# A change to a kernel

A Trainium2 kernel in raw Bass. Each change is traced through the code before it is run; then its result is given, and at the end why.

## The inputs

From the reference program:

~~~python
D_MODEL = 1024
BATCH = 1
SEQ = 256
DEPTH = 2
GRID_W = 64
N_MEM = 256
EPS = 1e-6
POOL_WIDTH = D_MODEL // 2
POOL_GROUPS = 4
POOL_GROUP_W = POOL_WIDTH // POOL_GROUPS
POOL_WINDOWS = (2, 4, 8, 16)
MLA_HEADS = 8
MLA_NOPE = 64
MLA_ROPE = 32
MLA_V = 64
MLA_QK = MLA_NOPE + MLA_ROPE
Q_LORA = D_MODEL // 4
KV_LORA = D_MODEL // 8
ROPE_THETA = 10000.0
Q_BLOCK = 128
W_IN_EVEN = POOL_WIDTH + Q_LORA + KV_LORA + MLA_ROPE
MIX_EVEN = POOL_WIDTH + MLA_HEADS * MLA_V
NA_HEADS = 16
NA_HEAD_DIM = 64
NA_KH = 8
NA_KW = 16
NA_WIDTH = NA_HEADS * NA_HEAD_DIM
MEM_HEADS = 4
MEM_HEAD_DIM = D_MODEL // MEM_HEADS
D_FF = 4 * D_MODEL
N_A = DEPTH // 2
N_B = DEPTH - N_A
D_FF_2 = 2816
D_RNN = 1280
N_GATE_BLOCKS = 5
GATE_BW = D_RNN // N_GATE_BLOCKS
CONV_WIDTH = 4
LRU_C = 8.0
N_HEADS = 16
HEAD_DIM = D_MODEL // N_HEADS
DILATION_PAIRS = ((128, 1), (512, 4), (2048, 16))
N_GROUPS = len(DILATION_PAIRS)
DEEPNORM_ALPHA = float((2 * DEPTH) ** 0.25)
LN_EPS = 1e-5
NEG_INF = -1e30
def setup_inputs(seed=0):
    out = dict(first_inputs(seed))
    for name, value in second_inputs(seed + 1).items():
        if name != "x":
            out[name + "_2"] = value
    return out
def setup_inputs(seed=0):
    import zlib
    import numpy as np
    out = dict(_drawn_inputs(seed))
    spreads = {}
    factors = {'mix_norm_g': 3.968,
     'xattn_norm_g': 8.0,
     'mem_q_g': 8.0,
     'mem_tok_norm_g': 8.0,
     'mem_k_g': 8.0,
     'pool_scale': 4.604,
     'q_lora_g': 8.0,
     'kv_lora_g': 8.0,
     'mla_q_g': 8.0,
     'mla_k_g': 8.0,
     'na_q_g': 8.0,
     'na_k_g': 8.0,
     'na_rpb': 5.233,
     'rg_conv_b_2': 5.529,
     'rg_gate_b_2': 45.699}
    for name, (base, spread) in spreads.items():
        noise = np.random.default_rng([zlib.crc32(name.encode()), seed]).standard_normal(out[name].shape)
        drawn = base * np.exp(spread * noise) if base else spread * noise
        out[name] = __import__('jax').numpy.asarray(drawn.astype(out[name].dtype))
    for name, factor in factors.items():
        out[name] = (out[name] * factor).astype(out[name].dtype)
    return out
~~~

## The kernel

This version passes the check below. Parts that the changes do not touch are left out, as marked.

~~~python
from contextlib import ExitStack
import numpy as np
import concourse.bass as bass
from concourse import mybir
F32 = mybir.dt.float32
F32R = mybir.dt.float32r
ALU = mybir.AluOpType
ACT = mybir.ActivationFunctionType
AX = mybir.AxisListType
P = 128
S = 256
D = 1024
# ... lines 13 to 16 left out
NA_HEADS = 16
# ... lines 18 to 22 left out
FC = 2816 // P
RC = 1280 // P
# ... lines 25 to 33 left out
RING = 4
# ... lines 35 to 39 left out
STREAM = [("mem_k", 8, 1024, 8), ("mem_v", 8, 1024, 4), ("in_t", 4, 1024, 4), ("in_pool", 4, 1024, 2),
# ... lines 41 to 66 left out
UNIT0 = starts(STREAM)
ACC0 = starts(STREAM, 3)
UNITS = {row[0]: row[1] for row in STREAM}
CHUNKS = {row[0]: row[3] for row in STREAM}
# ... lines 71 to 81 left out
PAIR0 = {"na": 0}
# ... lines 83 to 98 left out
class Pos:
    def __init__(self, base, i=0, per=0):
        self.base, self.i, self.per = base, i, per
    def __call__(self, k=0):
        if isinstance(self.i, int):
            return self.base + k + self.i * self.per
        return self.i * self.per + (self.base + k)
    def shift(self, k):
        return Pos(self.base + k, self.i, self.per)
    def slot(self):
        return self.base % RING
    def laps(self):
        return Pos(self.base // RING + 1, self.i, self.per // RING)()
# ... lines 112 to 126 left out
def build(nc, dram, out):
    ctx = ExitStack()
    with ctx:
# ... lines 130 to 141 left out
        act_both = sb("act_both", [P, FC, 2, S], F32R)
        act_hi, act_lo = act_both[:, :, 0, :], act_both[:, :, 1, :]
        big = sb("big", [P, 40, S])
# ... lines 145 to 148 left out
        pt = ctx.enter_context(nc.psum_tensor("pt", [P, 8, 512], F32))
        def chunks(t, k, n):
            return t[:, k:k + n, :].rearrange("p k s -> p (k s)")
# ... lines 152 to 198 left out
        eps, lneps = tiny[:, 0:1], tiny[:, 1:2]
# ... lines 200 to 204 left out
        warm = tiny[:, 58:59]
# ... lines 206 to 240 left out
        def gain(name, k=0, n=1, rows=P):
            return par[0:rows, PCOL[name] + k:PCOL[name] + k + n]
# ... lines 243 to 270 left out
        acc_free = sem("acc_free")
# ... lines 272 to 292 left out
        vec_normed = sem("vec_normed")
# ... lines 294 to 303 left out
        biased = sem("biased")
# ... lines 305 to 355 left out
        def _(sp):
# ... lines 357 to 363 left out
            for name, n, width, _ in STREAM:
                size = 4 if n % 4 == 0 else n
                for k, i in turns(sp, n, size, first=1):
                    for j in range(size):
                        u = Pos(UNIT0[name] + k + j, i, size)
# ... lines 369 to 378 left out
                        if name == "na_q" and k + j == 0:
                            at = CCOL["namask"]
                            for r in range(GRID_H):
                                sp.dma_start(na_mask[32 * r:32 * r + 32].rearrange("p (t c) -> p t c", t=2),
                                             dram["consts"][0:GRID_W, at:at + GRID_W].rearrange("(t p) c -> p t c", t=2)
                                             ).then_inc(mask_landed, 16)
                        if name == "na_k" and k + j < 7:
                            heads = [k + j]
                        elif name == "out_o" and k + j == 7:
                            heads = range(7, NA_HEADS)
                        else:
                            heads = []
                        for h in heads:
                            if h >= 4:
                                sp.wait_ge(bias_masked, h - 3)
                            for r in range(GRID_H):
# ... lines 395 to 408 left out
        def _(pe):
# ... lines 410 to 413 left out
            def halves(b, lhs_hi, lhs_lo, both, start, stop):
                nc.tensor.matmul(pt[:, b, :], lhs_hi, both.rearrange("p t s -> p (t s)"), start=start, stop=False)
                return nc.tensor.matmul(pt[:, b, 0:S], lhs_lo, both[:, 0, :], start=False, stop=stop)
            def abreast(name, wait_src, kq, wide, step, last, begin=0):
                pe.wait_ge(*wait_src(kq))
                w = slice(kq * P, kq * P + P)
                for j in range(begin, wide):
                    u = UNIT0[name] + j
                    if kq == 0:
                        pe.wait_ge(lo_split, u + 1)
                    mm = step(j, w_hi[:, u % RING, w], w_lo[:, u % RING, w], kq, kq == 0, last)
                    if last:
                        mm.then_inc(unit_used, 1)
            def first_high(name, source, apart):
                wide = range(3)
# ... lines 429 to 431 left out
                for j in wide:
                    pe.wait_ge(lo_split, UNIT0[name] + j + 1)
                    nc.tensor.matmul(pt[:, j, 0:S], w_hi[:, (UNIT0[name] + j) % RING, w], in_hi[:, 0, :],
                                     start=True, stop=False)
                for j in wide:
                    nc.tensor.matmul(pt[:, j, 0:S], w_lo[:, (UNIT0[name] + j) % RING, w], in_hi[:, 0, :],
                                     start=False, stop=False)
                pe.wait_ge(in_ready, IN0[source] + 1)
                for j in wide:
# ... lines 441 to 447 stand in the diff
                kpu = kc // upm
                def step(m, b, hi, lo, k, start, stop):
                    if whole:
                        return halves(b, hi, lo, in_both[:, k], start, stop)
                    if src is acts and m < m_n - 1 and not shift:
                        return halves(b, hi, lo, act_both[:, first_k + k], start, stop)
                    s_hi, s_lo = src
                    return three(pt[:, b, 0:S], hi, lo, s_hi[:, first_k + k, :], s_lo[:, first_k + k, :], start, stop)
                if m0 and not follows and not begun:
                    pe.wait_ge(acc_free, m0 - pending)
                done = 0
                if upm == 1 and wait_src:
                    if follows:
                        pe.wait_ge(acc_free, m0 - nb + wide)
# ... lines 462 to 468 stand in the diff
                        after()
                    done = wide
                size = nb if m_n % nb == 0 else m_n
                for k, i in turns(pe, m_n, size, first=1, last=1):
                    for j in range(size):
# ... lines 474 to 480 stand in the diff
                            u = Pos(u0 + (k + j) * upm + h, i, size * upm)
                            pe.wait_ge(lo_split, u(1))
                            for kk in range(kpu):
                                kq = h * kpu + kk
                                if k + j == 0 and wait_src:
                                    pe.wait_ge(*wait_src(kq))
                                w = slice(kk * P, kk * P + P)
                                mm = step(k + j, b, w_hi[:, u.slot(), w], w_lo[:, u.slot(), w], kq, kq == 0,
                                          kq == kc - 1 and not (shift and k + j > FIRST_MEAN))
                            if shift and k + j > FIRST_MEAN:
                                mm = nc.tensor.matmul(pt[:, b, 0:S], *shift, start=False, stop=True)
# ... lines 492 to 496 left out
            def from_act(name, count=lambda k: k + 1):
                return lambda k: (act_ready, ACT0[name] + count(k))
            def project_tokens(name, within=None):
                u0, halves = UNIT0[name], CHUNKS[name] // 2
                for n in range(halves):
                    pe.wait_ge(acc_free, ACC0[name] + 2 * n - 2)
                    for q in range(4):
                        u = u0 + 4 * n + q
                        pe.wait_ge(lo_split, u + 1)
                        for kk in range(2):
                            k = 2 * q + kk
                            w = slice(kk * 512, kk * 512 + 512)
                            for t in range(2):
                                ts = slice(t * P, t * P + P)
                                o = pt[:, 2 * n + t, :]
                                nc.tensor.matmul(o, in_hi[:, k, ts], w_hi[:, u % RING, w],
                                                 start=(k == 0), stop=False)
                                nc.tensor.matmul(o, in_lo[:, k, ts], w_hi[:, u % RING, w],
                                                 start=False, stop=False)
                                mm = nc.tensor.matmul(o, in_hi[:, k, ts], w_lo[:, u % RING, w],
                                                      start=False, stop=(k == DC - 1))
                        mm.then_inc(unit_used, 1)
                        if within:
                            within(4 * n + q)
# ... lines 521 to 559 left out
            def spread_pair(i, bank):
                for c in range(2):
                    at = 2 * i + c
                    mm = nc.tensor.matmul(pt[:, bank, c * S:c * S + S], heads_wide[:, at * P:at * P + P], all_rstd,
                                          start=True, stop=True)
                mm.then_inc(spread, 1)
# ... lines 566 to 609 left out
            ins, acts = (in_hi, in_lo), (act_hi, act_lo)
# ... lines 611 to 622 left out
            def kr_turn():
                pe.wait_ge(acc_free, ACC0["in_t"] + 4)
# ... lines 625 to 661 left out
            pe.wait_ge(acc_free, ACC0["in_pool"] + 2)
# ... lines 663 to 768 left out
            def memory_attention(l):
# ... lines 770 to 785 left out
                def score(h):
                    pe.wait_ge(acc_free, ACC0[f"mq{l}"] + 5 + h)
# ... lines 788 to 792 left out
                project(f"mo{l}", 8, acts, from_act(f"mem{l}", lambda k: k // 2 + 1))
            def mlp(l):
                for h in range(2):
                    project(f"ff1_{l}{h}", 8, ins, from_in(f"ff{l}") if h == 0 else None,
                            after=(lambda: stats(f"ff{l}")) if h == 0 else None, follows=True, whole=True)
                    project(f"ff2_{l}{h}", 16, acts, from_act(f"ff1_{l}{h}"), follows=True)
            memory_attention(0)
            mlp(0)
            project("na_q", 8, ins, from_in("mix1"), after=lambda: stats("mix1"),
# ... lines 802 to 831 stand in the diff
                    for h in (2 * p, 2 * p + 1):
                        keys = half(h, 8).rearrange("p (r c) -> p r c", r=GRID_H)[:, :, NA_FROM[t]:NA_FROM[t] + NA_COLS]
                        mm = nc.tensor.matmul(pt[:, NA_BANK[h % 4], t * S:t * S + NA_KEYS], half(h, 0)[:, t * P:t * P + P],
                                              keys, start=True, stop=True)
                        if t == 1:
                            mm.then_inc(scores_ready, 1)
# ... lines 838 to 846 left out
            def na_value(p):
                v = chunks(big, 16, 8)
                pe.wait_ge(turned_copied, h_na + 2 * p + 2)
                pe.wait_ge(act_ready, ACT0["na"] + p - 1)
                for kt in range(2):
                    for c in range(2):
                        at = kt * 1024 + (2 * p + c) * 64
# ... lines 854 to 870 stand in the diff
                for t in range(2):
                    mm = nc.tensor.matmul(pt[:, bank + t, 0:1], src[:, t * P:t * P + P], ones[:, 0:1],
                                          start=start, stop=not start)
                return mm
# ... lines 875 to 879 left out
            def into_layer_norm(name, kc, wait_src, n, first_k=0, wide=2, begun=0):
                def each(m):
                    if m.base == FIRST_MEAN - 1:
                        pe.wait_ge(first_sum, (FIRST_MEAN - 1) * (n + 1))
                        nc.tensor.matmul(pt[:, 4, 0:S], minus_mean if kc <= RC else ones, mean_sum, start=True, stop=True
                                         ).then_inc(mean_ready, 1)
                project(name, kc, acts, wait_src, each=each, first_k=first_k, follows=kc > 8,
                        shift=(minus_mean, mean_sum) if kc <= RC else None, wide=wide, begun=begun)
# ... lines 888 to 900 left out
            def swiglu(l, f, source, n):
                project(f"fi{l}{f}", 8, ins, from_in(source) if source else None, follows=True,
                        wide=2 if source == "b2" else 3, whole=True, high=None if source == "b2" else source)
# ... lines 904 to 908 left out
            for kq in range(1, DC):
                pe.wait_ge(in_ready, IN0["ln0"] + kq + 1)
# ... lines 911 to 949 left out
            pe.wait_ge(acc_free, ACC0["dq"] + 24)
# ... lines 951 to 1032 left out
        def _(act):
            links = [0]
            def link(ins):
                links[0] += 1
                ins.then_inc(act_step, 1)
                act.wait_ge(act_step, links[0])
            def split(u):
                if u.base >= TOTAL:
                    return
                w = slice(0, WIDTH[u.base])
                act.wait_ge(raw_landed[u.slot()], 16 * u.laps() if isinstance(u.i, int) else u.laps() * 16)
                if u.base >= RING:
                    act.wait_ge(unit_used, u(1 - RING))
                nc.scalar.activation(w_hi[:, u.slot(), w], raw[:, u.slot(), w], ACT.Copy).then_inc(hi_split, 1)
            def units(name, upm=1, before=None, after=None, hold=False):
                n = UNITS[name]
                size = 4 * upm if n % 4 == 0 else n
                for k, i in turns(act, n, size, last=1):
                    for j in range(size):
                        if before:
                            act.wait_ge(unit_used, Pos(UNIT0[name] + k + j, i, size)(1))
                            before(Pos(k + j, i, size))
                        if not (hold and k + j == n - 1):
                            split(Pos(UNIT0[name] + k + j + RING, i, size))
                        if after and j % upm == upm - 1:
                            after(Pos((k + j) // upm, i, size // upm))
            def prepare(name, src):
                for k in range(DC):
                    if name == "mt" and k % 4 == 0:
                        act.wait_ge(mem_landed[k // 4], 16)
                    nc.scalar.activation(in_hi[:, k, :], src[:, k, :], ACT.Copy,
                                         scale=gain(name, k)).then_inc(in_hi_ready, 1)
            def next_input(name):
                def go(m):
                    k = m.base
                    act.wait_ge(acc_free, ACC0[PRODUCER[name]] + k + 1)
                    nc.scalar.activation(in_hi[:, k, :], x[:, k, :], ACT.Copy,
                                         scale=1.0 if name == "b2" else gain(name, k)).then_inc(in_hi_ready, 1)
                return go
            def rms_root(name):
                n = RMS.index(name)
                act.wait_ge(stat_ready, n + 1)
                nc.scalar.activation(root, pt[:, 4, 0:S], ACT.Sqrt, bias=eps, scale=1.0 / D).then_inc(root_ready, 1)
# ... lines 1076 to 1080 left out
            def mem_k_norms(m):
                g = m.base
                if g < MEM_HEADS:
                    act.wait_ge(acc_free, ACC0["mem_k"] + 2 * g + 2)
# ... lines 1085 to 1088 left out
                if 1 <= g <= MEM_HEADS:
# ... lines 1090 to 1092 left out
                    nc.scalar.activation(hroot[(g - 1) % 2][:, 0:S], pt[:, 6 + (g - 1) % 2, 0:S], ACT.Sqrt,
                                         bias=eps, scale=1.0 / 256).then_inc(hroot_ready, 1)
# ... lines 1095 to 1098 left out
            def vec_roots(name, width, rows=0):
# ... lines 1100 to 1104 left out
                nc.scalar.activation(q_rstd[:, :, 0:h],
                                     pt[:, 7, 0:2 * HEADS].rearrange("p (t h) -> p t h", t=2)[:, :, 0:h],
                                     ACT.Sqrt, bias=eps, scale=1.0 / width).then_inc(vec_root, 1)
            def attend(name, heads, exps, width, out_of):
                h0 = HEAD0[name]
                for s in range(1, heads + 4):
# ... lines 1111 to 1116 left out
                    if s >= 4:
                        h = s - 4
                        act.wait_ge(heads_out, h0 + h + 1)
                        o, hi, _ = out_of(h)
                        nc.scalar.activation(hi, o, ACT.Copy).then_inc(act_hi_ready, 1)
# ... lines 1122 to 1128 left out
            def exps_plain(h):
                for t in range(2):
                    e = nc.scalar.activation(probs(h)[:, t * S:t * S + S], pt[:, h % 4, t * S:t * S + S], ACT.Exp,
                                             scale=q_rstd[:, t, h:h + 1], bias=nmax[h % 2][:, t:t + 1], accum_out=esum[h % 2][:, t:t + 1])
                return e
            def na_exps(h):
                act.wait_ge(max_ready, HEAD0["na"] + h + 1)
                if h >= 4:
                    act.wait_ge(probs_turned, HEAD0["na"] + h - 3)
                for t in range(2):
                    sums_t = na_sums[h % 4][:, t * NA_KEYS:t * NA_KEYS + NA_KEYS]
                    e = nc.scalar.activation(na_window(h, t), sums_t.rearrange("p (r c) -> p r c", r=GRID_H), ACT.Exp,
                                             bias=na_nmax[h % 4][:, t:t + 1], accum_out=na_esum[h % 4][:, t:t + 1])
                e.then_inc(exp_ready, 1)
            def na_copy(h):
                act.wait_ge(probs_turned, HEAD0["na"] + h + 1)
                act.wait_ge(heads_out, HEAD0["na"] + h // 2 * 2)
                nc.scalar.activation(na_probs_t(h), pt[:, NA_TURN_BANK[h % 2], :], ACT.Copy).then_inc(turned_copied, 1)
            def na_high(p):
# ... lines 1148 to 1158 stand in the diff
                        na_exps(2 * p + 4)
                        na_exps(2 * p + 5)
                na_high(PAIRS - 1)
            def dil_exps(h):
                v = dil_sums[h % 3]
                act.wait_ge(max_ready, HEAD0["dil"] + h + 1)
                for t, r in ((0, slice(0, P)), (1, slice(P, TRI))):
                    e = nc.scalar.activation(v[:, :, r], v[:, :, r], ACT.Exp, scale=-1.0, bias=dil_nmax[h % 4][:, t:t + 1],
# ... lines 1167 to 1187 left out
            nc.scalar.activation(sp_t, sp_s, ACT.Exp, scale=-1.0).then_inc(step0, 1)
# ... lines 1189 to 1197 left out
            act.wait_ge(unit_used, UNIT0["in_t"])
# ... lines 1199 to 1203 left out
            act.wait_ge(acc_free, ACC0["in_t"] + 3)
# ... lines 1205 to 1232 left out
            act.wait_ge(acc_free, ACC0["in_pool"] + 2)
# ... lines 1234 to 1247 left out
            def mla_query_dims(p):
                act.wait_ge(queries_turned, p + 1)
                nc.scalar.activation(chunks(big, 4 + 2 * p, 2)[0:MLA_QK], pt[0:MLA_QK, p, :], ACT.Copy,
                                     scale=gain("mlaq", rows=MLA_QK)).then_inc(query_dims, 1)
# ... lines 1252 to 1274 left out
            for g in range(4):
                nc.scalar.activation(act_hi[:, g, :], pt[:, 6 + g // 2, (g % 2) * S:(g % 2) * S + S],
                                     ACT.Copy, scale=gain("ps", g)).then_inc(act_hi_ready, 1)
# ... lines 1278 to 1307 left out
            def queries_after(name, norm, gained=False):
                def go(m):
                    root_at(norm)(m)
                    for c in range(3) if m.base == 3 else [m.base - 1] if m.base > 3 else []:
                        act.wait_ge(acc_free, ACC0[name] + c + 1)
# ... lines 1313 to 1324 left out
            def mlp(l):
                for h in range(2):
                    name = f"ff1_{l}{h}"
                    r0 = HALF0[name]
                    def relu_half(m):
                        if not isinstance(m.i, int) or m.base + r0 >= 2:
                            act.wait_ge(relu_ready, m.shift(r0)(-1))
                        nc.scalar.activation(act_c[m.base % 2], pt[:, m.base % 4, S:2 * S], ACT.Copy
                                             ).then_inc(half_copied, 1)
                    def relu_hi(m):
                        act.wait_ge(relu_ready, m.shift(r0)(1))
                        nc.scalar.activation(act_hi[:, m(), :], act_a[m.base % 2], ACT.Square
                                             ).then_inc(act_hi_ready, 1)
                        act.wait_ge(act_ready, m.shift(ACT0[name])(-1))
# ... lines 1339 to 1345 left out
            def first_units(name, before, after, middle):
                n, u0 = UNITS[name], UNIT0[name]
                for j in range(4):
# ... lines 1349 to 1354 left out
                    if j == 2:
                        for m in range(2):
                            after(Pos(m))
                            act.wait_ge(unit_used, u0 + m + 3)
                            before(Pos(m + 2))
                after(Pos(2))
                after(Pos(3))
                for k, i in turns(act, n - 4, 4, last=1):
                    for j in range(4):
                        act.wait_ge(unit_used, Pos(u0 + 4 + k + j, i, 4)(1))
                        before(Pos(4 + k + j, i, 4))
                        split(Pos(u0 + 4 + k + j + RING, i, 4))
# ... lines 1367 to 1369 left out
            def keys_after(m):
                c = m.base + DC - 1
                act.wait_ge(acc_free, ACC0["na_q"] + c + 1)
                vec_square("na", c, 0)
            def values_after(m):
                if m.base == 0:
# ... lines 1376 to 1387 stand in the diff
            na_attend()
            units("out_o", after=next_input("xa1"))
            memory_attention(1)
            mlp(1)
            def ln_squares(n):
                def square(k):
                    nc.scalar.activation(spare[:, k, :], y[:, k, :], ACT.Square).then_inc(lnsq_ready, 1)
                def after(m):
                    if m.base == 0:
                        nc.scalar.activation(warm, eps, ACT.Sqrt)
# ... lines 1398 to 1405 left out
            def layer_norm(n, held, last=False):
# ... lines 1407 to 1410 left out
                def shift(out, k):
                    return nc.scalar.activation(out[:, k, :], y[:, k, :], ACT.Identity, bias=gain("lnb", n * DC + k))
                for k in range(DC):
                    act.wait_ge(ln_scaled, DC * n + k + 1)
                    if last:
                        shift(x, k).then_inc(ln_out, 1)
                    else:
                        shift(in_hi, k).then_inc(in_hi_ready, 1)
                    if k == 1:
                        split(Pos(held))
                if not last:
                    for k in range(DC):
                        shift(x, k).then_inc(ln_out, 1)
            def swiglu(l, f, n):
# ... lines 1425 to 1427 left out
                def half(m):
                    p = Pos(m.base // 2, m.i, m.per // 2)
                    if m.base % 2 == 1:
                        act.wait_ge(act_ready, p.shift(a0)(-1))
                    nc.scalar.activation((act_c if m.base % 2 else act_b)[p.base % 2], pt[:, m.base % 4, S:2 * S],
                                         ACT.Copy).then_inc(half_copied, 1)
                def after(m):
                    p = Pos(m.base // 2, m.i, m.per // 2)
                    if m.base % 2 == 0:
                        act.wait_ge(acc_free, m.shift(m0)(1))
                        nc.scalar.activation(act_a[p.base % 2], act_b[p.base % 2], ACT.Silu).then_inc(silu_ready, 1)
                    else:
                        act.wait_ge(up_ready, p.shift(q0)(1))
# ... lines 1441 to 1477 left out
            def gelu(k):
                act.wait_ge(acc_free, ACC0["rg"] + RC + k)
                nc.scalar.activation(big[:, RC + k, :], pt[:, rg_bank(k), 0:S], ACT.Gelu_apprx_tanh
                                     ).then_inc(acc_free, 1)
            for n, (kind, i) in enumerate(RG_ORDER):
# ... lines 1483 to 1488 left out
                if kind == "u":
                    nc.scalar.activation(big[:, i, :], pt[:, i % 4, 0:S], ACT.Identity, bias=gain("cb", i),
                                         scale=gain("cw", 3 * RC + i)).then_inc(conv0, 1)
# ... lines 1492 to 1521 left out
        def _(dve):
            v = nc.vector
            links = [0]
            def link(ins):
                links[0] += 1
                ins.then_inc(dve_step, 1)
                dve.wait_ge(dve_step, links[0])
            def split(u):
                if u.base >= TOTAL:
                    return
                w = slice(0, WIDTH[u.base])
                dve.wait_ge(hi_split, u(1))
                v.tensor_tensor(w_lo[:, u.slot(), w], raw[:, u.slot(), w], w_hi[:, u.slot(), w].bitcast(F32),
                                ALU.subtract).then_inc(lo_split, 1)
            def units(name, upm=1, before=None, after=None, hold=False):
                n, u0 = UNITS[name], UNIT0[name]
                size = 4 * upm if n % 4 == 0 else n
                for k, i in turns(dve, n, size, last=1):
                    for j in range(size):
                        m = Pos((k + j) // upm, i, size // upm)
                        ends = j % upm == upm - 1
                        if before and ends:
                            dve.wait_ge(unit_used, Pos(u0 + k + j, i, size)(1))
                            before(m)
                        if not (hold and k + j == n - 1):
                            split(Pos(u0 + k + j + RING, i, size))
                        if after and ends:
                            if not before:
                                dve.wait_ge(unit_used, Pos(u0 + k + j, i, size)(1))
                            after(m)
            def input_low(name, src):
                def go(m):
                    k = m.base
                    dve.wait_ge(in_hi_ready, IN0[name] + k + 1)
                    hi = in_hi[:, k, :].bitcast(F32)
                    if name != "b2":
                        e = v.scalar_tensor_tensor(out=in_lo[:, k, :], in0=src[:, k, :], scalar=gain(name, k),
                                                   in1=hi, op0=ALU.mult, op1=ALU.subtract)
                    else:
                        e = v.tensor_tensor(in_lo[:, k, :], src[:, k, :], hi, ALU.subtract)
                    e.then_inc(in_ready, 1)
                return go
            def prepare(name, src):
                for k in range(DC):
                    input_low(name, src)(Pos(k))
# ... lines 1567 to 1571 left out
            def scaled_to(t, at, name, base=0):
                def go(m):
                    if m.base == 0 and name:
                        rms_reciprocal(name)
# ... lines 1576 to 1586 stand in the diff
                dve.wait_ge(cols_ready, nth)
                link(v.tensor_copy(rcol, pt[:, 5, 0:2 * P].rearrange("p (t c) -> p t c", t=2)[:, :, 0]))
            def vec_reciprocal(name, rows=0):
                dve.wait_ge(vec_root, ONCE[name])
# ... lines 1591 to 1596 left out
            def norm_pair(i, at, bank, factor):
                dve.wait_ge(spread, PAIR0["na"] + i + 1)
                o = chunks(big, at + 2 * i, 2)
                v.scalar_tensor_tensor(out=o, in0=o, scalar=factor, in1=pt[:, bank, :], op0=ALU.mult, op1=ALU.mult
                                       ).then_inc(vec_normed, 1)
            def tokens(name, dest, width, scaled=True, after_split=None, by_dve=2, hold=False):
                u0, halves = UNIT0[name], CHUNKS[name] // 2
                for n in range(halves):
                    for q in range(4):
                        if not (hold and 4 * n + q == 4 * halves - 1):
                            split(Pos(u0 + 4 * n + q + RING))
                        if after_split:
                            after_split(4 * n + q)
                    if n >= by_dve:
                        continue
                    dve.wait_ge(unit_used, u0 + 4 * n + 4)
                    for t in range(2):
                        at = t * width + n * 512
                        if scaled:
                            e = v.tensor_scalar(dest[:, at:at + 512], pt[:, 2 * n + t, :], rcol[:, t:t + 1], None,
                                                ALU.mult)
                        else:
                            e = v.tensor_copy(dest[:, at:at + 512], pt[:, 2 * n + t, :])
                        e.then_inc(acc_free, 1)
# ... lines 1621 to 1631 left out
            def attend(name, heads, maxes, norms, out_of, first=None):
                h0 = HEAD0[name]
                for s in range(heads + 4):
# ... lines 1635 to 1644 left out
                    if s >= 4:
                        h = s - 4
                        dve.wait_ge(act_hi_ready, ACT0[name] + h + 1)
                        o, hi, lo = out_of(h)
                        v.tensor_tensor(lo, o, hi.bitcast(F32), ALU.subtract).then_inc(act_ready, 1)
# ... lines 1650 to 1658 left out
            def na_maxes(h):
                dve.wait_ge(scores_ready, HEAD0["na"] + h + 1)
                dve.wait_ge(bias_masked, h + 1)
                for t in range(2):
                    ts = slice(t * NA_KEYS, t * NA_KEYS + NA_KEYS)
                    e = v.scalar_tensor_tensor(out=na_sums[h % 4][:, ts], in0=pt[:, NA_BANK[h % 4], t * S:t * S + NA_KEYS],
                                               scalar=q_rstd[:, t, h:h + 1], in1=na_bias[h % 6][:, ts],
                                               op0=ALU.mult, op1=ALU.add)
                e.then_inc(biased, 1)
                dve.wait_ge(biased, h + 1)
                v.tensor_reduce(na_nmax[h % 4], na_sums[h % 4].rearrange("p (t k) -> p t k", t=2), AX.X, ALU.max,
                                negate=True).then_inc(max_ready, 1)
            def na_norms(h):
                dve.wait_ge(exp_ready, HEAD0["na"] + h + 1)
# ... lines 1673 to 1678 left out
                    e = v.tensor_scalar(pr, pr, na_esum[h % 4][:, t:t + 1], None, ALU.mult)
                e.then_inc(even_normed, 1)
            def na_low(p):
                dve.wait_ge(act_hi_ready, ACT0["na"] + p + 1)
# ... lines 1683 to 1694 stand in the diff
                    if p >= 1:
                        na_low(p - 1)
                na_low(PAIRS - 1)
            def dil_maxes(h):
# ... lines 1699 to 1702 left out
                for t, r in ((0, slice(0, P)), (1, slice(P, TRI))):
                    e = v.tensor_tensor_reduce(out=dil_sums[h % 3][:, :, r], in0=pt[:, 3 * (h % 2):3 * (h % 2) + 3, r],
                                               in1=dist[:, :, r], scale=-slope, scalar=-NEG, op0=ALU.add, op1=ALU.min,
# ... lines 1706 to 1735 left out
            v.scalar_tensor_tensor(out=gain("nak"), in0=gain("naq"), scalar=0.125, in1=gain("nak"),
                                   op0=ALU.mult, op1=ALU.mult)
# ... lines 1738 to 1759 left out
            dve.wait_ge(unit_used, UNIT0["mem_v"] + 8)
# ... lines 1761 to 1837 left out
            v.tensor_tensor(ends, q_cos, q_sin, ALU.add).then_inc(q_roped, 1)
# ... lines 1839 to 1909 left out
            def mlp(l):
                for h in range(2):
                    m0 = ACC0[f"ff1_{l}{h}"]
                    h0 = HALF0[f"ff1_{l}{h}"]
                    def relu(m):
                        t = act_c[m.base % 2]
                        dve.wait_ge(half_copied, m.shift(h0)(1))
                        v.tensor_tensor(t, pt[:, m.base % 4, 0:S], t, ALU.add).then_inc(acc_free, 1)
                        if m.base == 0 and isinstance(m.i, int) and h == 0:
                            rms_reciprocal(f"ff{l}")
                        if not isinstance(m.i, int) or m.base + h0 >= 2:
                            dve.wait_ge(relu_squared, m.shift(h0)(-1))
                        dve.wait_ge(acc_free, m.shift(m0)(1))
                        v.scalar_tensor_tensor(out=act_a[m.base % 2], in0=t, scalar=0.0,
                                               in1=rstd, op0=ALU.max, op1=ALU.mult).then_inc(relu_ready, 1)
                    if h == 0:
# ... lines 1926 to 1934 left out
                        for k, i in turns(dve, UNITS[name] - 4, 4, last=1):
                            for j in range(4):
                                dve.wait_ge(unit_used, Pos(u0 + 4 + k + j, i, 4)(1))
                                relu(Pos(4 + k + j, i, 4))
                                split(Pos(u0 + 4 + k + j + RING, i, 4))
                    else:
                        units(f"ff1_{l}{h}", before=relu)
                    units(f"ff2_{l}{h}", upm=2, before=add_to_x(),
                          after=input_low(("mix1", "b2")[l], x) if h == 1 else None)
# ... lines 1944 to 1949 left out
                    rms_reciprocal("mix1")
                v.tensor_tensor(big[:, m.base, :].rearrange("p (t r c) -> p t r c", t=2, r=GRID_H),
                                columns_first(pt[:, m.base % 4, 0:S]), columns_first(rstd), ALU.mult).then_inc(acc_free, 1)
# ... lines 1953 to 1967 stand in the diff
                def go(m):
                    b = m.base
                    o = pt[:, b % 4, 0:S]
                    if b == 0 and n:
                        dve.wait_ge(ln_out, DC * n)
                    if b <= FIRST_MEAN:
                        e = v.scalar_tensor_tensor(out=y[:, b, :], in0=x[:, b, :], scalar=ALPHA, in1=o,
                                                   op0=ALU.mult, op1=ALU.add)
                    else:
                        e = v.tensor_tensor(y[:, b, :], y[:, b, :], o, ALU.add)
                    if b < DC - 1:
                        link(e)
                        e = v.tensor_tensor(y[:, b, :], y[:, b, :], pt[:, b % 4, S:2 * S], ALU.add)
                    e.then_inc(acc_free, 1)
                    if b == FIRST_MEAN:
# ... lines 1983 to 1985 left out
                        for k in range(b + 1):
                            v.tensor_tensor(y[:, k, :], y[:, k, :], ln_shift, ALU.add).then_inc(centred, 1)
# ... lines 1988 to 1992 left out
            def into_y_centred(n):
                def go(m):
# ... lines 1995 to 1997 left out
                    v.scalar_tensor_tensor(out=y[:, b, :], in0=x[:, b, :], scalar=ALPHA, in1=pt[:, b % 4, 0:S],
                                           op0=ALU.mult, op1=ALU.add).then_inc(acc_free, 1)
                    if b == FIRST_MEAN:
                        dve.wait_ge(mean_ready, n + 1)
                        dve.wait_ge(acc_free, LN_ACC[n] + b + 1)
                        for k in range(b + 1):
                            v.tensor_tensor(y[:, k, :], y[:, k, :], pt[:, 4, 0:S], ALU.add).then_inc(centred, 1)
                return go
            def layer_norm(n, held, last=False):
# ... lines 2007 to 2021 left out
                for k in range(DC + 2):
# ... lines 2023 to 2027 left out
                    if k >= 2 and not last:
                        dve.wait_ge(in_hi_ready, IN0[f"ln{n}"] + k - 1)
                        v.scalar_tensor_tensor(out=in_lo[:, k - 2, :], in0=y[:, k - 2, :],
                                               scalar=gain("lnb", n * DC + k - 2), in1=in_hi[:, k - 2, :].bitcast(F32),
                                               op0=ALU.add, op1=ALU.subtract).then_inc(in_ready, 1)
                split(Pos(held))
            def swiglu(l, f, n):
# ... lines 2035 to 2038 left out
                def halves(m):
                    p = Pos(m.base // 2, m.i, m.per // 2)
                    t = (act_c if m.base % 2 else act_b)[p.base % 2]
                    dve.wait_ge(half_copied, m.shift(h0)(1))
                    v.tensor_tensor(t, pt[:, m.base % 4, 0:S], t, ALU.add).then_inc(acc_free, 1)
                    if m.base % 2 == 1:
                        dve.wait_ge(silu_ready, p.shift(q0)(1))
                        dve.wait_ge(acc_free, m.shift(m0)(1))
                        v.scalar_tensor_tensor(out=t, in0=t, scalar=0.5, in1=act_a[p.base % 2],
                                               op0=ALU.mult, op1=ALU.mult).then_inc(up_ready, 1)
# ... lines 2049 to 2065 left out
            def gated(n):
                for q in range(2):
# ... lines 2068 to 2070 left out
                    v.scalar_tensor_tensor(out=big[:, c, :], in0=act_b[q], scalar=1.0, in1=big[:, c, :],
                                           op0=ALU.add, op1=ALU.mult).then_inc(gated_in, 1)
# ... lines 2073 to 2086 left out
            def lru_product(p):
                dve.wait_ge(acc_free, ACC0["rg"] + RC + 2 * p + 2)
# ... lines 2089 to 2123 left out
            def query(m):
                dve.wait_ge(half_copied, m.shift(HALF0["dq"])(1))
                v.tensor_tensor(big[:, m(), :], pt[:, m.base % 4, 0:S], big[:, m(), :], ALU.add).then_inc(acc_free, 1)
# ... lines 2127 to 2133 left out
        def _(pool):
            g_ = nc.gpsimd
            def squares(name, src):
                n = RMS.index(name)
                for k in range(DC):
                    if name == "mt" and k % 4 == 0:
                        pool.wait_ge(mem_landed[k // 4], 16)
                    if name not in ("mt", "mix0"):
                        pool.wait_ge(acc_free, ACC0[PRODUCER[name]] + k + 1)
# ... lines 2143 to 2147 left out
                    if summed:
                        pool.wait_ge(sq_made, (DC - 1) * (n - 2) + k)
                        pool.wait_ge(sq_ready, DC * n + k)
                        g_.tensor_tensor(y[:, 0, :], y[:, 0, :], y[:, k, :], ALU.add).then_inc(sq_ready, 1)
# ... lines 2152 to 2158 left out
            def relu_square(l, h):
                name = f"ff1_{l}{h}"
                for k, i in turns(pool, 16, 4):
                    for j in range(4):
                        m = Pos(k + j, i, 4)
                        pool.wait_ge(relu_squared, m.shift(HALF0[name])(1))
                        g_.tensor_tensor(act_lo[:, m(), :], act_b[j % 2], act_hi[:, m(), :].bitcast(F32), ALU.subtract
                                         ).then_inc(act_ready, 1)
            def swiglu_lo(l, f):
                name = f"fi{l}{f}"
                for k, i in turns(pool, FC, 2):
                    for j in range(2):
                        m = Pos(k + j, i, 2)
                        pool.wait_ge(act_hi_ready, m.shift(ACT0[name])(1))
# ... lines 2173 to 2185 left out
            for h in range(NA_HEADS):
                pool.wait_ge(bias_landed[h % 4], 64 * (h // 4 + 1))
                if h == 3:
                    pool.wait_ge(vec_sum, VEC0["na"] + 16)
# ... lines 2190 to 2194 left out
                    pool.wait_ge(spread, PAIR0["na"] + 4)
                if h >= 6:
                    if h % 2:
                        na_norm(h - 6)
                    pool.wait_ge(biased, h - 5)
# ... lines 2200 to 2213 left out
            def norm_sums(n):
# ... lines 2215 to 2220 left out
                for k in range(1, DC - 1):
# ... lines 2222 to 2224 left out
                    g_.tensor_tensor(spare[:, 0, :], spare[:, 0, :], spare[:, k, :], ALU.add).then_inc(sq_sum, 1)
# ... lines 2226 to 2249 left out
            for h in range(HEADS):
# ... lines 2251 to 2254 left out
                g_.tensor_tensor(dil_probs(h), sv[:, 0, :], sv[:, 1, :], ALU.add).then_inc(pool_step, 1)
                pool.wait_ge(pool_step, h + 1)
                g_.tensor_tensor(dil_probs(h), dil_probs(h), sv[:, 2, :], ALU.add).then_inc(group_sum, 1)
# ... lines 2258 to 2275 left out
def constants():
# ... lines 2277 to 2298 left out
    for g, w in enumerate(POOL_WINDOWS):
        lo = np.clip(t - w // 2, 0, S - 1)
        hi = np.clip(t + w - 1 - w // 2, 0, S - 1)
# ... lines 2302 to 2378 left out
~~~

## The check

Each version is built for the chip and then run in the instruction-level simulator with its race detector on. The run must end, and the outputs must be finite and agree with the reference within bounds. A version can fail by a data race, a semaphore race, a deadlock, NaN or inf, wrong values, a read of memory that it has not written, or a refusal by the build. The simulator fills memory that was never written with NaN and refuses most reads of bytes that still belong to an earlier tile. The race detector takes semaphore waits and drains, with what follows from them, as order. Queue order serves between TensorE's matmuls and transposes, except in the row-tile case below; on another engine it does not order a compute instruction's write after an earlier compute instruction's read, whatever the distance. It also counts as data races, when nothing orders them, two engines on one PSUM bank and 32-partition quadrant, reads included; two matmuls from different row tiles of one tiling mode into one bank and quadrant; and two Pool instructions in which different Q7 cores both read or both write the same 16 partitions, the cores being counted from each operand's start partition. A wait on an engine's compute instruction covers its earlier compute instructions. Most reads of SBUF or PSUM bytes last written under another tensor's name are refused, padding included.

## Change 1, to the kernel above

~~~diff
--- before.py
+++ after.py
@@ -441,7 +441,7 @@
                     nc.tensor.matmul(pt[:, j, at:at + S], w_hi[:, (UNIT0[name] + j) % RING, w], in_lo[:, 0, :],
                                      start=False, stop=False)
             def project(name, kc, src, wait_src=None, after=None, each=None, first_k=0, pending=0,
-                        follows=False, wide=2, whole=False, high=None, shift=None, begun=0):
+                        follows=False, wide=2, whole=False, high=None, shift=None, begun=0, bank0=0):
                 u0, m0, m_n = UNIT0[name], ACC0[name], CHUNKS[name]
                 upm = 2 if kc > 11 else 1
                 nb = 4
@@ -462,7 +462,7 @@
                     if high:
                         first_high(name, high, whole)
                     for kq in range(1 if high else begun, kc):
-                        abreast(name, wait_src, kq, wide, lambda b, *args: step(0, b, *args), kq == kc - 1)
+                        abreast(name, wait_src, kq, wide, lambda b, *args: step(0, bank0 + b, *args), kq == kc - 1)
                     if each:
                         each(Pos(0))
                     if after:
@@ -474,7 +474,7 @@
                         if k + j < done:
                             continue
                         m = Pos(m0 + k + j, i, size)
-                        b = (k + j) % nb
+                        b = bank0 + (k + j) % nb
                         if k + j >= nb or follows:
                             pe.wait_ge(acc_free, m(1 - nb))
                         for h in range(upm):
@@ -802,30 +802,26 @@
                     each=sums_behind("na", -2, 3), follows=True)
             project("na_k", 8, ins, each=sums_behind("na", 6, 0), follows=True)
             columns_of_rstd("mix1", 2)
-            def na_spread(i):
-                if i >= 2:
-                    pe.wait_ge(vec_normed, PAIR0["na"] + i - 1)
-                spread_pair(i, 4 + i % 2)
             def in_values(i):
                 for c in ((13, 14), (15,), ())[min(i, 2)]:
                     vec_sum_of("na", c)
                 if i == 4:
                     pe.wait_ge(vec_rstd, ONCE["na"])
                     pe.wait_ge(heads_wide_ready, 1)
-                    na_spread(0)
-                    na_spread(1)
-                if i == 6:
-                    na_spread(2)
-                    na_spread(3)
-            project_tokens("na_v", within=in_values)
+                    for n in range(4):
+                        spread_pair(n, 4 + n)
+                if i in (5, 6):
+                    na_scores(i - 5)
             def half(h, base):
                 return big[64 * (h % 2):64 * (h % 2) + 64, base + h // 2, :]
             h_na = HEAD0["na"]
             def na_scores(p):
                 if p == 0:
+                    pe.wait_ge(vec_normed, PAIR0["na"] + 2)
+                if p == 1:
+                    pe.wait_ge(acc_free, ACC0["na_v"] + 2)
+                if p == 2:
                     pe.wait_ge(vec_normed, PAIR0["na"] + 4)
-                if p == 1:
-                    pe.wait_ge(acc_free, ACC0["na_v"] + 4)
                 if p >= 2:
                     pe.wait_ge(biased, 2 * p - 2)
                 for t in range(2):
@@ -854,17 +850,25 @@
                         mm = nc.tensor.matmul(pt[64 * c:64 * c + 64, NA_OUT_BANK[p % 2], 0:S], v[:, at:at + 64],
                                               na_probs_t(c)[:, kt * S:kt * S + S], start=(kt == 0), stop=(kt == 1))
                 mm.then_inc(heads_out, 2)
-            na_scores(0)
+            def out_o_abreast(k):
+                if k == 0:
+                    pe.wait_ge(biased, NA_HEADS - 2)
+                abreast("out_o", from_act("na"), k, 2,
+                        lambda b, hi, lo, kq, start, stop: halves(4 + b, hi, lo, act_both[:, kq], start, stop), False)
+            project_tokens("na_v", within=in_values)
+            pe.wait_ge(acc_free, ACC0["na_v"] + 4)
             pe.wait_ge(pads_zeroed, 1)
-            na_scores(1)
             na_scores(2)
             for p in range(PAIRS):
                 na_turn(2 * p)
                 na_turn(2 * p + 1)
                 if p + 3 < PAIRS:
                     na_scores(p + 3)
+                for k in {4: (0,), 5: (1, 2), 6: (3, 4), 7: (5,)}.get(p, ()):
+                    out_o_abreast(k)
                 na_value(p)
-            project("out_o", 8, acts, from_act("na"))
+            out_o_abreast(6)
+            project("out_o", 8, acts, from_act("na"), begun=7, bank0=4)
             memory_attention(1)
             mlp(1)
             def column_sums(bank, src, start):
@@ -1148,11 +1152,13 @@
                 act.wait_ge(heads_out, HEAD0["na"] + 2 * p + 2)
                 nc.scalar.activation(grid_rows(act_hi[:, p, :]), na_out(p), ACT.Copy).then_inc(act_hi_ready, 1)
             def na_attend():
-                for h in range(4):
-                    na_exps(h)
+                na_exps(2)
+                na_exps(3)
                 for p in range(PAIRS):
                     na_copy(2 * p)
                     na_copy(2 * p + 1)
+                    if p == 1:
+                        split(Pos(UNIT0["na_v"] + 7 + RING))
                     if p >= 1:
                         na_high(p - 1)
                     if p + 2 < PAIRS:
@@ -1376,12 +1382,16 @@
                     keys_after(Pos(DC))
                 if m.base == 2:
                     vec_roots("na", 64, HEADS)
+                if m.base == 4:
+                    nc.scalar.activation(warm, eps, ACT.Exp)
+                if m.base == 5:
+                    na_exps(0)
+                    na_exps(1)
             units("na_q", after=queries_after("na_q", "mix1"))
             units("na_k", after=keys_after)
             units("na_v", after=values_after, hold=True)
             act.wait_ge(unit_used, UNIT0["na_v"] + 8)
             act.wait_ge(acc_free, ACC0["na_v"] + 2)
-            split(Pos(UNIT0["na_v"] + 7 + RING))
             for t in range(2):
                 nc.scalar.activation(chunks(big, 16, 8)[:, 1024 * t + 512:1024 * t + 1024], pt[:, 2 + t, :], ACT.Copy,
                                      scale=rcol[:, t:t + 1]).then_inc(acc_free, 1)
@@ -1576,11 +1586,12 @@
                     v.tensor_tensor(t[:, Pos(at + m.base, m.i, m.per)(), :], pt[:, m.base % 4, 0:S], rstd,
                                     ALU.mult).then_inc(acc_free, 1)
                 return go
-            def add_to_x():
+            def add_to_x(bank0=0):
                 def go(m):
+                    b = bank0 + m.base % 4
                     if m.base < DC - 1:
-                        link(v.tensor_tensor(x[:, m(), :], x[:, m(), :], pt[:, m.base % 4, S:2 * S], ALU.add))
-                    v.tensor_tensor(x[:, m(), :], x[:, m(), :], pt[:, m.base % 4, 0:S], ALU.add
+                        link(v.tensor_tensor(x[:, m(), :], x[:, m(), :], pt[:, b, S:2 * S], ALU.add))
+                    v.tensor_tensor(x[:, m(), :], x[:, m(), :], pt[:, b, 0:S], ALU.add
                                     ).then_inc(acc_free, 1)
                 return go
             def columns(name, nth):
@@ -1683,12 +1694,12 @@
                 v.tensor_tensor(grid_rows(act_lo[:, p, :]), na_out(p), grid_rows(act_hi[:, p, :]).bitcast(F32),
                                 ALU.subtract).then_inc(act_ready, 1)
             def na_attend():
-                for h in range(4):
-                    na_maxes(h)
                 for p in range(-1, PAIRS):
                     if p + 1 < PAIRS:
                         na_norms(2 * p + 2)
                         na_norms(2 * p + 3)
+                    if p == 1:
+                        split(Pos(UNIT0["na_v"] + 7 + RING))
                     if p + 3 < PAIRS:
                         na_maxes(2 * p + 6)
                         na_maxes(2 * p + 7)
@@ -1953,15 +1964,20 @@
             units("na_q", after=na_queries)
             units("na_k", after=scaled_to(big, 8, None))
             columns("mix1", 3)
-            def key_norms(q):
+            def after_values(q):
                 if q == 2:
                     vec_reciprocal("na", HEADS)
-                if q in (4, 6):
-                    for i in (q - 4, q - 3):
-                        norm_pair(i, 8, 4 + i % 2, gain("nak"))
-            tokens("na_v", chunks(big, 16, 8), 1024, after_split=key_norms, by_dve=1)
+                if q == 4:
+                    for i in range(4):
+                        norm_pair(i, 8, 4 + i, gain("nak"))
+                    na_maxes(0)
+                    na_maxes(1)
+                if q == 5:
+                    na_maxes(2)
+                    na_maxes(3)
+            tokens("na_v", chunks(big, 16, 8), 1024, after_split=after_values, by_dve=1, hold=True)
             na_attend()
-            units("out_o", before=add_to_x(), after=input_low("xa1", x))
+            units("out_o", before=add_to_x(4), after=input_low("xa1", x))
             memory_attention(1)
             mlp(1)
             def into_y(n):
~~~

### Trace

1. Hunks in order.
- `project` gains `bank0=0`. The abreast step uses `bank0 + b`, and the loop uses `b = bank0 + (k + j) % nb`.
- PE `in_values`: all four `spread_pair(n, 4 + n)` at i == 4 (banks 4 to 7), `na_scores(0)` at i == 5, `na_scores(1)` at i == 6. `na_scores` waits become `vec_normed` +2 (p 0), `acc_free` `ACC0["na_v"] + 2` (p 1), `vec_normed` +4 (p 2).
- PE tail: new `out_o_abreast(k)` into banks 4 and 5 for k = 0..6, `project_tokens` moved down, wait `acc_free` +4, `project("out_o", begun=7, bank0=4)`.
- ACT `na_attend`: only exps 2 and 3 up front, the held split (unit `UNIT0["na_v"] + 11`) at p == 1.
- ACT `values_after`: a `warm` Exp at unit 4, exps 0 and 1 at unit 5. The old held split is removed.
- DVE `add_to_x(bank0)`.
- DVE `na_attend`: maxes 0..3 removed, held split at p == 1.
- DVE `after_values`: four `norm_pair` plus maxes 0 and 1 at q == 4, maxes 2 and 3 at q == 5, `hold=True`, `add_to_x(4)`.

2. Banks during na_v. `CHUNKS` gives halves = 2: units 0..3 accumulate in banks 0 and 1, units 4..7 in banks 2 and 3. The definition of `NA_BANK` is left out. The old code gives bounds. `na_scores(0)` ran before `acc_free` +4, so heads 0 and 1 avoided banks 2 and 3. It waited for `vec_normed` +4, which freed banks 4 and 5. The new p == 1 runs while banks 2 and 3 accumulate and waits only for the banks 0 and 1 evacuation (`acc_free` +2). The old p == 1 wait was +4. If `NA_BANK[2:4]` were 2 and 3, the score matmuls would write banks still accumulating. The printed lines do not settle this; the diff shows no change to the constant.

3. Spread into banks 6 and 7 at i == 4. Earlier users: ACT `vec_roots` reads bank 7, and `columns` reads bank 5. PE waits `vec_rstd`, which follows DVE `vec_reciprocal`, which waits `vec_root`. That orders bank 7. DVE `columns` copies with `link` before `vec_reciprocal`, so bank 5 is free too. The vec sums sit behind the same chain. Bank 6 users are left out.

4. `na_scores(0)` waits `vec_normed` +2: pairs 0 and 1 are normed, `big` chunks 8..11, banks 4 and 5 read. Heads 0 and 1 read keys in chunk 8; heads 2 and 3 read chunk 9, also covered by +2. For p == 2, chunk 10 is pair 1, and +4 covers everything later. If heads 0 and 1 score into banks 4 and 5, the DVE reads of those banks are complete. DVE then reads banks 6 and 7, which are different banks.

5. Deadlock in the na_v ring, with U = `UNIT0["na_v"]`. PE unit u needs `lo_split` u+1. DVE at q splits U+q+4, needing ACT `hi_split`, needing `unit_used` U+q+1.
- DVE q == 4: split U+8 (PE unit 4 done), norm pairs (spread after unit 4), `na_maxes(0)` waits `scores_ready`. PE unit 5 was split at q == 1, so it runs and issues scores 0.
- `bias_masked` 1..4 comes from Pool. h == 3 waits `vec_sum` +16, made by PE at i == 1. The `spread` +4 wait is met at i == 4.
- DVE q == 5: split U+9 needs ACT split at j = 5, which precedes `after(5)`. Maxes 2 and 3 need scores 1, after PE unit 6 (split at q == 2) and `acc_free` +2 (DVE after q == 3).
- ACT `after(5)` waits `max_ready` 1 and 2, from DVE q == 4. ACT j = 6 splits U+10.
No cycle forms here.

6. Held split U+11, out_o unit 3 (na_v has 8 units). ACT does it at p == 1 after `unit_used` U+8, long met. DVE does it at its p == 1 after norms 4 and 5, which need ACT exps 4 and 5 (end of ACT p == 0). ACT p == 1 copies 2 and 3 need turns 2 and 3, norms 2 and 3 (DVE p == 0) and `heads_out` +2 from `na_value(0)`. None depends on DVE p == 1. `hi_split` counts stay in order: U+8, +9, +10, +11.

7. `out_o_abreast`. k == 0 sits at p == 4 after `na_scores(7)` and waits `biased` 14: heads 0..13 are read out of PSUM. Heads 14 and 15 use `NA_BANK[2]`, `NA_BANK[3]`, heads 12 and 13 use `NA_BANK[0:2]`. This is consistent with `NA_BANK[0:2]` = 4, 5. `na_maxes(13)` is DVE p == 3, after norms 8 and 9 and the split, which need exps 8 and 9 (ACT p == 2). Reachable. Source waits: k needs `act_ready` k+1, i.e. `na_low(k)` at DVE p = k+1, after ACT `na_high(k)` at ACT p = k+1. At PE p == 5, k = 2; p == 6, k = 4; p == 7, k = 5. At p == 6, k = 4 needs ACT p == 5: copies 10 and 11, needing turns (PE p == 5) and `heads_out` +10 (value 4). DVE p == 5 needs norms 12 and 13, exps at ACT p == 4. All precede. k = 6 after value 7 is met. `NA_TURN_BANK` and `NA_OUT_BANK` are left out; a conflict with banks 4 and 5 is not shown.

8. Remaining banks of out_o. With `begun` = 7 the `pending` wait is skipped. kq = 7 finishes banks 4 and 5, with `unit_used` incremented. It waits `act_ready` +8, so `na_low(7)` is done, which covers all DVE attention reads and, through `act_hi_ready`, all ACT ones. Chunks 2 and 3 then go to banks 6 and 7 safely. Chunks 4..7 wait `acc_free` m−3. `step(0, ...)` takes `halves` since `src is acts`, matching the first seven steps; `add_to_x(4)` sums both halves for m < 7.

9. After out_o. `mq1` follows and uses banks 0..3, free since attention ended. Its `stats("xa1")` writes bank 4, read by `rms_root`. Bank 4 was last read by DVE for chunk 4; stats needs squares of all x chunks, each waiting `acc_free` up to +8. Later users of banks 5..7 follow `in_ready` from the last `input_low`, after the last add. Ordered.

10. `warm` Exp. It writes `warm` with no semaphore. Earlier ACT writes of `warm` are far back and covered by later waits on ACT instructions; it reads only `eps`. The operand is legal.

11. Exps 0 and 1 write `na_window`. The old order placed them after `unit_used` U+8. Now they run while PE still reads `in_hi` and `in_lo` and accumulates in banks 2 and 3. The storage behind `na_window`, `na_sums` and the pad zeroing is left out. Pool's `spread` +4 wait now passes at i == 4; keys squares are summed by then. ACT does not wait `pads_zeroed` in either version, but the earlier start shortens the chain; `max_ready` follows `bias_masked`, a Pool increment covering earlier Pool work. No overlap is shown.

12. Weighing. No deadlock, count mismatch or uncovered access appears in the printed lines. The riskiest new access is `na_scores(1)` during the accumulation in banks 2 and 3, closed by `pe.wait_ge(acc_free, ACC0["na_v"] + 2)` only where heads 2 and 3 score into banks 0 and 1; the weakening from +4 leaves a bank race possible. The forecast is a pass, with a data race as the next most likely result.

Verdict before the run: it passes the check (chance of passing: 57 in 100).

### Result

The version deadlocked.

~~~text
DeadlockException: Deadlock detected!
simulate(): machine quiescent with 5 timeline(s) still parked — deadlock:
  Core 0: PE waits for PL, PL waits for SP, SP waits for DVE, DVE waits for PE.
  The program has branches, so an instruction said to be still to come may never run.
  Core 0: PE is stuck at I-4531 (EventSemaphore, just before kernel.py:840): odd_normed (Sem164) is 0 and must be >= 1. PL I-18115 (TensorScalarPtr, kernel.py:2199) would add 1, but comes 2 instructions after I-18113, where PL is stuck; 7 more instructions would add to it.
  Core 0: PL is stuck at I-18113 (EventSemaphore, just before kernel.py:2199): bias_landed3 (Sem110) is 64 and must be >= 128. SP I-484 (DMACopy, kernel.py:396) would add 16, but comes 1 instruction after I-482, where SP is stuck; 11 more instructions would add to it.
  Core 0: SP is stuck at I-482 (DMACopy, kernel.py:378): lo_split (Sem116) is 142 and must be >= 143. DVE I-15569 (TensorTensor, kernel.py:1544) would add 1, but comes 12 instructions after I-15550, where DVE is stuck; 233 more instructions would add to it.
  Core 0: DVE is stuck at I-15550 (EventSemaphore, just before kernel.py:1675): scores_ready (Sem161) is 18 and must be >= 19. PE I-4539 (Matmult, kernel.py:830) would add 1, but comes 7 instructions after I-4531, where PE is stuck; 29 more instructions would add to it.
  ... the rest is left out
~~~

## Trying a fix

PE waits for `odd_normed` 1. Pool adds it in turn 7, after `bias_landed3` 128, head 7's bias. SP issues that only behind `out_o` unit 7, whose load waits for `lo_split` 143; 142 is reached, so the missing split is likely the held one, `out_o` unit 3. DVE is parked at `scores_ready` 19, likely `na_maxes(6)` of its p == 0; PE issues those scores only after `na_turn(1)`. The change put both held splits at p == 1, behind this. ACT's row is cut, but its p == 0 `na_copy(1)` also waits for that turn. A repair must put both halves ahead of head 1's turn: ACT before its copies, since moving DVE alone would leave `hi_split` missing, and DVE before `na_maxes(6)`. Exps 2 and 3 keep their early place.

~~~diff
--- before.py
+++ after.py
@@ -1155,9 +1155,8 @@
                 na_exps(2)
                 na_exps(3)
+                split(Pos(UNIT0["na_v"] + 7 + RING))
                 for p in range(PAIRS):
                     na_copy(2 * p)
                     na_copy(2 * p + 1)
-                    if p == 1:
-                        split(Pos(UNIT0["na_v"] + 7 + RING))
                     if p >= 1:
                         na_high(p - 1)
@@ -1699,5 +1698,5 @@
                         na_norms(2 * p + 2)
                         na_norms(2 * p + 3)
-                    if p == 1:
+                    if p == 0:
                         split(Pos(UNIT0["na_v"] + 7 + RING))
                     if p + 3 < PAIRS:
~~~

ACT splits after exps 2 and 3, whose maxima DVE makes during `na_v`, so `hi_split` no longer needs a turn. DVE then splits after norms 2 and 3 and before `na_maxes(6)`, which frees SP, Pool and PE. Each split still runs once, in order, after `unit_used` for `na_v` unit 7. The remaining risk is a race hidden so far, in left-out bank constants or in the early `out_o` products; it weighs less than the closed cycle. Chance of passing: 82 in 100.

The patched version passed the check.

The run confirms that the circle is gone and that no other fault reaches the check; it was not run on a chip. The patch cures the fault. It gives up the later place of the held split, not the early scores. "A repair must put both halves ahead of head 1's turn" is too strong: SP's order of bias loads, printed too, is another place. No run tested either hunk alone.

## Why change 1 failed

The rule comes from the code and the message: each engine stops at its wait, so a circle of waits never opens. In the passing kernel the circle had no start, since `tokens` split this unit at q == 7, before `na_attend`. A chip would hang too (not run): the Trainium skill, "Debugging Trainium Hangs", names unsatisfiable semaphore waits as a cause.

The trace in hindsight. Step 6 went wrong: "None depends on DVE p == 1." It followed the split only through PE, ACT and DVE, and no step visited SP. It assumed that delaying a `lo_split` increment delays only PE. The printed `RING = 4` and DVE's read of `raw[:, u.slot(), w]` tie the split to the refill of that slot by SP.

Step 6 also gave "norms 2 and 3 (DVE p == 0)". DVE does call `na_norms` for both there, but it increments `even_normed`; the odd heads are Pool's, under `if h % 2:` with `na_norm(h - 6)`. It also skipped `na_maxes(6)` and `na_maxes(7)`, which precede the split. "Reachable" in step 7 and "No deadlock" in step 12 fall with it.

The bank race suspected in steps 2 and 12 was not reported: the patched version passes with the +2 wait kept.

To carry over. When a change delays the instruction that frees a ring slot, find the DMA that refills that slot, list what the issuing engine queues behind it, and follow those loads through every engine, Pool included, back to the waits that now precede the delayed instruction.
